# A change to a kernel

A Trainium2 kernel in raw Bass. Each change is traced through the code before it is run; then its result is given, and at the end why.

## The inputs

From the reference program:

~~~python
D_MODEL = 1024
BATCH = 1
SEQ = 128
DEPTH = 1
DEC_BATCH = 1
DEC_SEQ = 1024
PAST_LEN = 128
GRID_W = 64
D_MIX = D_MODEL
D_HY = D_MIX // 2
D_ML = D_MIX - D_HY
ML_HEADS = 4
ML_HD = D_ML // ML_HEADS
CHUNK = 128
HY_BANDS = 16
HY_EMB = 2 * HY_BANDS + 1
HY_FFN = 64
HY_DECAY_TARGET = 1e-2
HY_FAST_DECAY_PCT = 0.3
HY_SLOW_DECAY_PCT = 1.5
HY_MIN_DECAY = math.log(HY_DECAY_TARGET) / HY_SLOW_DECAY_PCT
HY_MAX_DECAY = math.log(HY_DECAY_TARGET) / HY_FAST_DECAY_PCT
D_FF = 2816
N_GATES = 4 * ML_HEADS
N_IN = 3 * D_HY + 4 * D_ML + N_GATES
N_MOD = 6 * D_MODEL
EPS = 1e-6
F32 = jnp.float32
kernel_name = 'hyena_mlstm_prefix_diffusion_step'
~~~

The reference program's inputs, by name, type and shape:

~~~text
x_prompt: float32 [1, 128, 1024]
x_sample: float32 [1, 1024, 1024]
state_mlstm_C: float32 [1, 1, 2, 4, 128, 128]
state_mlstm_n: float32 [1, 1, 2, 4, 128]
state_mlstm_m: float32 [1, 1, 2, 4]
c: float32 [1, 1024]
c_ctx: float32 [1024]
ada_w: float32 [1, 1024, 6144]
ada_b: float32 [1, 6144]
norm_mix_w: float32 [1, 1024]
w_in: float32 [1, 1024, 3600]
b_gate: float32 [1, 16]
hy_conv_w: float32 [1, 3, 1536]
hy_conv_b: float32 [1, 1536]
hy_filt_w1: float32 [1, 33, 64]
hy_filt_b1: float32 [1, 64]
hy_filt_w2: float32 [1, 64, 64]
hy_filt_b2: float32 [1, 64]
hy_filt_w3: float32 [1, 64, 64]
hy_filt_b3: float32 [1, 64]
hy_filt_w4: float32 [1, 64, 1024]
hy_freq: float32 [1, 64]
hy_bias: float32 [1, 512]
ml_conv_w: float32 [1, 3, 1024]
ml_conv_b: float32 [1, 1024]
ml_norm_w: float32 [1, 512]
w_out: float32 [1, 1024, 1024]
norm_ffn_w: float32 [1, 1024]
ffn_w_up: float32 [1, 1024, 5632]
ffn_conv_w: float32 [1, 3, 3, 5632]
ffn_conv_b: float32 [1, 5632]
ffn_w_down: float32 [1, 2816, 1024]
final_norm_w: float32 [1024]
~~~

## The kernel

This version passes the check below. Parts that the changes do not touch are left out, as marked.

~~~python
import math
from contextlib import ExitStack
import numpy as np
import concourse.bass as bass
from concourse import mybir
F32 = mybir.dt.float32
F32R = mybir.dt.float32r
ALU = mybir.AluOpType
ACT = mybir.ActivationFunctionType
P = 128
D = 1024
KD = D // P
LS, LP = 1024, 128
T = LS + LP
NB, BW = 3, 384
assert NB * BW == T
DH = 512
CH = DH // P
HEADS, HD = 4, 128
DFF = 2816
JF = DFF // P
QOFF, KOFF, VOFF, OOFF, GOFF = 3 * DH, 4 * DH, 5 * DH, 6 * DH, 7 * DH
W_IN_UNITS = [DH, DH + 256, 2 * DH, 2 * DH + 256, 0, 256] + [QOFF + 256 * i for i in range(8)]
EPS = 1e-6
UNIT = 2048
NT = T // P
ROWS = 64
PK = HEADS * NT
# ... lines 29 to 47 left out
def positions(L):
# ... lines 49 to 53 left out
    deltas = np.abs(lin(dmin, dmax, DH))
    decay = np.exp((-t * deltas[None, :]).astype(np.float64)).astype(np.float32)
    return z, decay
def constants():
    zs, ds = positions(LS)
    zp, dp = positions(LP)
    zT = np.zeros((P, DH + LP))
    zT[0:33] = np.concatenate([zs[0:DH], zp], 0).T
    zT[64:97, 0:DH] = zs[DH:].T
# ... lines 63 to 70 left out
    for kt in range(2):
        rows = slice(P * kt, P * kt + P)
        for a in range(2):
            for r in range(4):
                for b in range(2):
                    fwd_units[kt, :, a, r, b, :] = turn[a][r][rows, P * b:P * b + P].T
# ... lines 77 to 81 left out
    prompt = np.stack([c.T, sn.T, c * (2.0 / 256), sn * (2.0 / 256)], 1).reshape(P, 4 * P)
# ... lines 83 to 111 left out
    def load(self, sp, u, src, view=None):
# ... lines 113 to 131 left out
def load_forward(sp, ring, io, u, at=0):
# ... lines 133 to 138 left out
def load_w_out(sp, ring, io, u, at=0):
    ring.load(sp, at + u, io["w_out"][0, :, 256 * u:256 * u + 256].rearrange("(k p) c -> p k c", p=P), lambda r: cols(r, 256))
def weigh_rows(nc, mem, raw, done):
    for h in range(HEADS):
# ... lines 143 to 225 left out
WT = T + GAP
# ... lines 227 to 236 left out
def project_and_hyena(nc, io, mem, dram, x, h_hi, h_lo, stage, first_memory, last_out):
# ... lines 238 to 241 left out
    with Phase(nc, "hyf") as mid:
        vs = mid.sb("v_spectrum", [P, 8, DH // 2])
        cross = mid.sb("cross", [P, 8, DH // 2])
        ks = mid.sb("k_spectrum", [P, 8, DH // 2])
        v_hi = mid.sb("v_hi", [P, NT, DH], F32R)
        v_lo = mid.sb("v_lo", [P, NT, DH], F32R)
        c_hi = mid.sb("c_hi", [P, UNIT // 2], F32R)
        c_lo = mid.sb("c_lo", [P, UNIT // 2], F32R)
    with Phase(nc, "hyi") as late:
        i_hi = late.sb("i_hi", [P, 2, UNIT], F32R)
        i_lo = late.sb("i_lo", [P, 2, UNIT], F32R)
        y_hi = late.sb("y_hi", [P, 2 * DH], F32R)
        y_lo = late.sb("y_lo", [P, 2 * DH], F32R)
        y_raw = late.sb("y_raw", [P, 2 * DH])
        even = late.sb("even", [P, CH, DH])
        conv_p = late.sb("conv_p", [P, DH])
        value = late.sb("value", [P, T])
        x0 = late.sb("x0", [P, 2, T])
# ... lines 260 to 262 left out
    with Phase(nc, "proj") as ph:
# ... lines 264 to 328 left out
        rows_out = ph.sem("scan_rows_out")
# ... lines 330 to 333 left out
        ends, after, starts = chunks[:, 0:2, :], chunks[:, 2, :], chunks[:, 3, :]
        start, end, wc, m0 = (small[:, i:i + 1] for i in range(4))
        DIRS = (slice(0, PK), slice(64, 64 + PK))
        ROWS_OF = (slice(0, HEADS), slice(32, 32 + HEADS))
        def in_time(a, d):
            return a if d == 0 else a[:, ::-1]
        def packed(row):
            return row.rearrange("h (c t) -> (h c) t", t=P)
# ... lines 342 to 436 left out
        def by_two(a):
            return a[:].rearrange("p a c -> p (a c)").rearrange("p (t c) -> p t c", c=DH)
        blk = ph.block()
        @blk.sync
        def _(sp):
# ... lines 442 to 446 left out
            def store(n):
# ... lines 448 to 450 left out
                if k == "tokens":
# ... lines 452 to 456 left out
                    sp.dma_start(dram[name][3 * b:3 * b + 3, :, off:off + 256].rearrange("t p c -> p t c"),
# ... lines 458 to 467 left out
                dst = dram[k][b % CH]
                sp.dma_start(dst[:, 0:LS], src[:, 0:LS]).then_inc(sem, 16)
                sp.dma_start(dst[:, LS:T], src[:, PROMPT]).then_inc(sem, 16)
            def load_spectrum(kt):
                if kt < 0:
                    sp.wait_ge(gated, CH)
                    sp.dma_start(by_two(ks)[:, 0:2], dram["kt_prompt"]).then_inc(k_in, 16)
                else:
                    sp.wait_ge(folded, kt + 1)
                    sp.dma_start(ks[:], dram["kt"][kt]).then_inc(k_in, 16)
            def store_spectrum(kt):
                sp.wait_ge(folded, kt + 2)
                if kt < 0:
                    sp.dma_start(dram["yp"], by_two(vs)[:, 0:2]).then_inc(spectrum_out, 16)
                else:
                    sp.dma_start(dram["ys"][kt], tiles(kt)[0][:]).then_inc(spectrum_out, 16)
# ... lines 484 to 492 left out
            def load_y(g):
                if g == 0:
                    sp.wait_ge(sums_done, 9)
                    sp.wait_ge(spectrum_out, 16)
                    sp.dma_start(y_raw[:].rearrange("p (t c) -> p t c", c=DH), dram["yp"]).then_inc(y_in, 16)
                    return
                sp.wait_ge(spectrum_out, 16 * 5)
                sp.wait_ge(y_lo_done, g)
                p, c = (g - 1) // CH, (g - 1) % CH
                dst = y_raw[:].rearrange("p (k a c) -> p k a c", k=2, a=4)
                for kt in range(2):
                    src = dram["ys"][2 * kt + c // 2]
                    sp.dma_start(dst[:, kt], src[:, 4 * p:4 * p + 4, (c % 2) * P:(c % 2 + 1) * P]).then_inc(y_in, 16)
            def load_block(c):
                if c:
                    sp.wait_ge(finished, c)
                if c >= 2:
                    sp.wait_ge(y_out, 16 * (c - 1))
                for n in (hv_items[c], x0_items[c]):
                    s = count(n, *STORED) - 1
                    sp.wait_ge(stored[s % ST], 32 * (s // ST + 1))
                sp.dma_start(value[:], dram["hv"][c]).then_inc(v_in, 16)
                sp.dma_start(x0[:, c % 2, :], dram["x0"][c]).then_inc(v_in, 16)
            def store_block(c):
                if c >= CH:
                    return
                sp.wait_ge(finished, c + 1)
                sp.dma_start(dram["y"][c], x0[:, c % 2, :]).then_inc(y_out, 16)
            def gate_transfers(n):
                if n == 3:
                    sp.wait_ge(evac, count(2, "gates", "tokens"))
                    for i in range(2):
                        for d in range(2):
                            p0 = 64 * i + 32 * d
                            sp.dma_start(dram["gate_rows"][i, d], mem["gates"][p0:p0 + HEADS, :]).then_inc(gates_out, 16)
                if n == 22:
                    sp.wait_ge(gates_out, 64)
                    sp.wait_ge(rows_clear, 3)
                    for i, dst in enumerate((gi, gf)):
                        for d in range(2):
                            sp.dma_start(dst[DIRS[d], :], packed(dram["gate_rows"][i, d])).then_inc(gates_in, 16)
                    for d in range(2):
                        sp.dma_start(m0[ROWS_OF[d], :], io["state_mlstm_m"][0, 0, d].rearrange("(h o) -> h o", o=1)).then_inc(m0_in, 16)
                if n == 26:
                    sp.wait_ge(gate_max, 1)
                    for d in range(2):
                        last = (P - 1) * (1 - d)
                        for i, src in enumerate((g_max, g_b)):
                            sp.dma_start(dram["chunk_ends"][i, d].rearrange("(p o) -> p o", o=1), src[DIRS[d], last:last + 1])\
                              .then_inc(ends_out, 16)
                    sp.wait_ge(ends_out, 64)
                    for d in range(2):
                        for i in range(2):
                            sp.dma_start(ends[ROWS_OF[d], i, :], dram["chunk_ends"][i, d].rearrange("(h c) -> h c", c=NT))\
                              .then_inc(ends_in, 16)
                if n == 28:
                    sp.wait_ge(starts_made, 1)
                    for d in range(2):
                        sp.dma_start(dram["chunk_starts"][d].rearrange("(h c) -> h c", c=NT), starts[ROWS_OF[d], :])\
                          .then_inc(starts_out, 16)
                    sp.wait_ge(starts_out, 32)
                    for d in range(2):
                        sp.dma_start(start[DIRS[d], :], dram["chunk_starts"][d].rearrange("(p o) -> p o", o=1)).then_inc(starts_in, 16)
                if n == 31:
# ... lines 557 to 563 stand in the diff
                sp.wait_ge(c_lo_done, max(1, h - 1))
                half = slice(UNIT // 2 * ((h - 1) % 2), UNIT // 2 * ((h - 1) % 2) + UNIT // 2)
                sp.dma_start(constant_raw(h), io["k_fwd"][(h - 1) // 4][:, half]).then_inc(c_in[constant_kind(h)], 16)
            for n in range(len(items)):
                u = items[n][2]
                if n in (13, 15):
                    load_constants(5 if n == 13 else 6)
                if n == first_item(u):
                    if u + 2 < len(units):
                        weights_ready(sp, u + 1)
                        c0 = units[u + 2]
                        sp.dma_start(cols(raw(u + 2), 256), io["w_in"][0, :, c0:c0 + 256].rearrange("(k p) c -> p k c", p=P))\
                          .then_inc(loaded, 16)
                if n == 4:
                    sp.dma_start(constant_raw(0), io["k_prompt"]).then_inc(c_in[0], 16)
                if n == 9:
                    load_spectrum(-1)
                if n == 10:
                    load_constants(1)
                    load_constants(2)
                if n in (11, 19):
                    store_spectrum((n - 13) // 2)
                if n == 11:
                    load_spectrum(0)
                if n == 19:
                    load_inverse(0)
                    load_y(0)
                if n in (21, 22):
                    load_inverse(n - 20)
                if 21 <= n <= 28:
                    load_y(n - 20)
                if n == 27:
                    weights_ready(sp, 13)
                    sp.wait_ge(i_lo_done, 3)
                    for i in range(2):
                        sp.dma_start(cols(mem["w_raw"][:, i, :], 256), io["w_out"][0, :, 256 * i:256 * i + 256]
                                     .rearrange("(k p) c -> p k c", p=P)).then_inc(w_out_in, 16)
                if n > 26:
                    store_block(n - 27)
                if 26 <= n < 30:
                    load_block(n - 26)
                gate_transfers(n)
                if kind(n) in STORED:
                    store(n)
                if n in (13, 15, 17):
                    kt = (n - 13) // 2
                    store_spectrum(kt)
                    load_spectrum(kt + 1)
            sp.wait_ge(rows_out, 16 * 6)
            sp.wait_ge(w_out_in, 32)
            sp.wait_ge(y_out, 16 * CH)
            total = count(len(items) - 1, *STORED) - ST
            for i in range(ST):
                sp.wait_ge(stored[i], 32 * ((total - i + ST - 1) // ST))
        @blk.gpsimd
        def _(pool):
            nc.gpsimd.memset(gw[:], 0.0).then_inc(gw_zero, 1)
            nc.gpsimd.memset(gb[:], 0.0).then_inc(gw_zero, 1)
            def split_unit_lo(u):
                pool.wait_ge(w_hi_done, u)
                dst = mem["w_lo"][:, split_at(u), :]
                nc.gpsimd.tensor_tensor(dst, raw(u), mem["w_hi"][:, split_at(u), :].bitcast(F32), ALU.subtract)\
                  .then_inc(w_lo_done, 1)
            for n in range(CHUNKS):
                if lo_splitter(n) == "pool":
                    split_chunk_lo(nc.gpsimd, n)
                if n == 18:
                    split_unit_lo(1)
            pool.wait_ge(gw_hi, 1)
            nc.gpsimd.tensor_tensor(gl[:], gw[:], gh[:].bitcast(F32), ALU.subtract).then_inc(gw_lo, 1)
            def split_constants_lo(h):
                pool.wait_ge(c_hi_done, h + 1)
                n = constant_width(h)
                nc.gpsimd.tensor_tensor(c_lo[:, 0:n], constant_raw(h), c_hi[:, 0:n].bitcast(F32), ALU.subtract).then_inc(c_lo_done, 1)
            def constants_between(n, i):
                what, r = part_at(n, i)
                if what == "prompt":
                    split_constants_lo(1)
                if what == "sums" and r < 7:
                    split_constants_lo(r + 2)
            for n in range(len(items)):
                u = items[n][2]
                if n == 10:
                    split_constants_lo(0)
                constants_between(n, 0)
                if n == 21:
                    pool.wait_ge(sums_done, 9)
                    for a in (gi, gf, small):
                        nc.gpsimd.memset(a[:], 0.0).then_inc(rows_clear, 1)
                if kind(n) == "k":
                    pool.wait_ge(silued, count(n, "q", "k"))
                    nc.gpsimd.tensor_scalar(stage_of(n), stage_of(n), HD ** -0.5, 0.0, ALU.mult, ALU.add).then_inc(scaled, 1)
                if n == last_item(u) and u + 2 < len(units):
                    split_unit_lo(u + 2)
                constants_between(n, 2)
            pool.wait_ge(w_out_hi, 1)
            nc.gpsimd.tensor_tensor(mem["w_lo"][:, 1, :], mem["w_raw"][:, 1, :], mem["w_hi"][:, 1, :].bitcast(F32), ALU.subtract)
        @blk.tensor
        def _(pe):
            def norm_chunk(n):
                g, k = n // KD, n % KD
                if n >= 2:
                    pe.wait_ge(full_done, n - 1)
                for i, t in enumerate(GROUPS[g]):
                    last = nc.tensor.transpose(ps[:, 6 + n % 2, i * P:(i + 1) * P], x[:, t, k * P:(k + 1) * P], mem["ident"][:])
                last.then_inc(turned, 1)
            def block_pieces(n, w_hi, w_lo, pieces, chunks):
                out = product_at(n)
                return product(nc, [out[:, a:z] for a, z in pieces], w_hi, w_lo, lambda k, i: h_hi[:, k, pieces[i][0]:pieces[i][1]],
                               lambda k, i: h_lo[:, k, pieces[i][0]:pieces[i][1]], chunks,
                               first=chunks[0] == 0, last=chunks[-1] == KD - 1)
            def weights(n):
# ... lines 676 to 704 left out
            def sums(h):
# ... lines 706 to 718 left out
                on = slice(half * (DH // 2), (half + 1) * (DH // 2))
                for i in range(2):
                    for q in range(2):
                        r = residue(sine, i, q)
                        last = product(nc, [ps[:, 6 + i, q * (DH // 2):(q + 1) * (DH // 2)]], lambda t: ch[:, 2 * r + t, :],
# ... lines 724 to 726 left out
            def transform_back(g):
# ... lines 728 to 736 left out
                if g == 0:
                    yh, yl = (a[:].rearrange("p (t c) -> p t c", c=DH) for a in (y_hi, y_lo))
# ... lines 739 to 792 left out
        def _(act):
# ... lines 794 to 881 left out
            for n in range(len(items)):
# ... lines 883 to 894 left out
                if k == "gates":
                    out = product_at(n)
                    nc.scalar.activation(mem["gates"][:, 0:LS], out[:, 0:LS], ACT.Identity, bias=gb[:, 0:1])
                    nc.scalar.activation(mem["gates"][:, LS:T], out[:, PROMPT], ACT.Identity, bias=gb[:, 0:1]).then_inc(evac, 1)
# ... lines 899 to 922 left out
        def _(dve):
# ... lines 924 to 997 left out
            def finish(c):
# ... lines 999 to 1006 left out
                step.do(stt(out=value[:, LS:T], in0=conv_p[:, c * P:(c + 1) * P], scalar=gain_p, in1=value[:, LS:T],
# ... lines 1008 to 1044 left out
            def gate_parts(n):
# ... lines 1046 to 1051 left out
                if n == 25:
# ... lines 1053 to 1058 left out
                    for d, on in enumerate(DIRS):
# ... lines 1060 to 1062 left out
                    for d, on in enumerate(DIRS):
# ... lines 1064 to 1080 left out
                if n == 29:
# ... lines 1082 to 1085 left out
                    for d, on in enumerate(DIRS):
# ... lines 1087 to 1122 left out
FW = DH + LP
def modulation_and_taps(nc, io, mem, k_hi, k_lo):
# ... lines 1125 to 1128 left out
    with Phase(nc, "filt") as ph:
# ... lines 1130 to 1134 left out
        w4 = ph.sb("w4", [P, 2 * DH])
        w4_pm = ph.sb("w4_pm", [P, 2, DH])
# ... lines 1137 to 1141 left out
        summed = ph.sb("summed", [P, 2, 2, DH])
        largest = ph.sb("largest", [P, DH])
        decay = ph.sb("decay", [P, 2, DH])
        size = ph.sb("size", [P, 2, 2, DH])
        arg, turns = (size[:].rearrange("p a b c -> p (a b c)")[:, i * FW:(i + 1) * FW] for i in range(2))
        absum = ph.sb("absum", [P, 2, DH])
# ... lines 1148 to 1151 left out
        rows_in = ph.sem("rows_in")
# ... lines 1153 to 1206 left out
        def positions_of(j):
            if j == NT - 1:
                return 0, slice(DH, FW)
# ... lines 1210 to 1215 left out
        def _(sp):
# ... lines 1217 to 1228 left out
            for p in range(PARTS):
# ... lines 1230 to 1236 left out
                if p == 2:
                    sp.wait_ge(zeroed, 1)
                    for dst, src in loads:
                        sp.dma_start(dst, src).then_inc(rows_in, 16)
# ... lines 1241 to 1243 left out
        def _(pool):
# ... lines 1245 to 1248 left out
            a, b = w4[:, 0:DH], w4[:, DH:2 * DH]
# ... lines 1250 to 1263 left out
        def _(pe):
# ... lines 1265 to 1301 left out
            for layer in range(1, 3):
                mlp_layer(layer)
                if layer == 2:
                    pe.wait_ge(rows_in, 16 * n_rows)
# ... lines 1306 to 1462 left out
def filter_spectra(nc, io, mem, dram, x_hi, x_lo, norm, stage):
    STEPS4 = [(kt, half) for kt in range(2) for half in range(2)]
    HC2 = DH // 2
    with Phase(nc, "kt") as ph:
# ... lines 1467 to 1479 left out
        prompt = stage[:, 0, 0:2 * DH].rearrange("p (a c) -> p a c", a=2)
# ... lines 1481 to 1487 left out
        def _(sp):
# ... lines 1489 to 1494 left out
            sp.dma_start(dram["kt_prompt"], prompt).then_inc(prompt_out, 16)
            for n in range(4):
                sp.wait_ge(spec_done, n + 1)
                sp.dma_start(dram["kt"][n], spec[:, n % 2]).then_inc(spec_out[n % 2], 16)
# ... lines 1499 to 1538 left out
            ring.split_hi(act, 2)
            for g in range(12):
                n = g // 3
                act.wait_ge(full, g + 2)
                if n and g % 3 == 0:
                    act.wait_ge(spec_done, n)
                if n and g % 3 == 2:
                    act.wait_ge(read, g - 2)
                nc.scalar.activation(low_part(g).rearrange("p a c -> p (a c)"), pair(g)[:, 1, :], ACT.Copy).then_inc(odd, 1)
                if g == 7:
                    ring.split_hi(act, 3)
                if g % 3 == 2:
                    if n >= 2:
                        norm.take_root(act, n - 2)
                    if n >= 1:
                        norm.squares(act, n - 1)
            norm.take_root(act, 2)
        @blk.vector
        def _(dve):
            step = Chain(dve, step_sem)
            tt = nc.vector.tensor_tensor
            dve.wait_ge(full, 1)
            nc.vector.tensor_copy(prompt, pair(2)).then_inc(prompt_read, 1)
            for g in range(12):
                n = g // 3
                bank, low = pair(g)[:, 0, :].rearrange("p (a c) -> p a c", c=HC2), low_part(g)
                dve.wait_ge(odd, g + 1)
                if g % 3 < 2:
                    m = g % 3
                    step.do(tt(parts[:, 4 * m:4 * m + 2, :], bank, low, ALU.add))
                    tt(low[:, m, :], bank[:, m, :], low[:, m, :], ALU.subtract).then_inc(read, 1)
                    continue
                tt(parts[:, 3:7:3, :], bank, low, ALU.subtract).then_inc(read, 1)
                dve.wait_ge(read, g + 1)
                if n >= 2:
                    dve.wait_ge(spec_out[n % 2], 16)
                butterflies(step, tt, spec[:, n % 2], parts)
                dve.sem_inc(spec_done, 1)
                if n >= 2:
                    norm.scale(dve, n - 2)
                if n >= 1:
                    norm.mean(dve, n - 1)
            norm.scale(dve, 2)
G_SRC, G_FLOOR, G_STATE = range(3)
def chunk_units():
    units = [(0, 8, 0, True), (1, 8, 0, True)]
    for j in range(8):
        units += [(0, j, 1, j < 7), (1, 7 - j, 1, j < 7)]
    return units
def phase_mixer(nc, io, mem, dram, x, mean_sq, last_out):
    with Phase(nc, "mlstm") as outer:
        hacc = outer.sb("h", [P, NT, HEADS, HD])
        C = outer.sb("C", [P, 2, 8, HD + 1])
        sum_sq = outer.sb("sum_sq", [P, NT, HEADS])
        parts_in = {c: outer.sem(f"output_parts_in{c}") for c in range(NT)}
        chunk_scan(nc, io, mem, dram, x, hacc, C, sum_sq, parts_in, last_out)
        mixer_output(nc, io, mem, dram, x, hacc, C, sum_sq, parts_in, mean_sq)
def chunk_scan(nc, io, mem, dram, x, hacc, C, sum_sq, parts_in, last_out):
    ps = mem["psum"]
    units = chunk_units()
    N = len(units)
# ... lines 1600 to 1606 stand in the diff
            order.append(un[1])
    first_unit = {c: min(n for n, un in enumerate(units) if un[1] == c) for c in order}
    second_unit = {c: max(n for n, un in enumerate(units) if un[1] == c) for c in order}
    def is_first(n):
        return first_unit[units[n][1]] == n
    def updates_before(n):
        return sum(1 for i in ups if i < n)
    def updates_upto_same(n):
        d, c, s, _ = units[n]
        last = [i for i in ups if i < n and units[i][0] == d and units[i][2] == s]
        return updates_before(last[-1]) + 1 if last else 0
    with Phase(nc, "scan") as ph:
        mask = ph.sb("mask", [P, 2, P])
        col = ph.sb("col", [P, 3, P])
        wcb = ph.sb("wcb", [P, P])
        q, k = x[:, 0:HC, :], x[:, HC:KD, :]
        kn = ph.sb("k_tok", [P, NT, HC, HD])
        v = ph.sb("v", [P, NT, HC, HD + 1])
        c_rows = ph.sb("c_rows", [P, 8, HD])
        n_rows = ph.sb("n_rows", [8, HD])
        spread = ph.sb("rows_spread", [P, RB, 2, HC, P])
        top = ph.sb("top", [P, 2, HC, P])
        dec = ph.sb("decay", [P, 2, HC, P])
        prob = ph.sb("prob", [P, 2, HC, P])
        qw = ph.sb("weighted_q", [P, 2, HC, P])
        wv = ph.sb("weighted_v", [P, 2, HC, E])
        den = ph.sb("den", [P, 2, HC])
        first_exp = ph.sb("first_exp", [P, 1])
        square = ph.sb("square", [P, HC, HD])
        squared = ph.sem("squared")
        w_out_hi = ph.sem("w_out_hi")
        mask_in = ph.sem("mask_in")
        chunk_in = [ph.sem(f"keys_and_queries_in{c}") for c in range(NT)]
        v_in = [ph.sem(f"values_in{c}") for c in range(NT)]
        c_in = ph.sem("state_in")
        cleared = ph.sem("state_cleared")
        ones_set = ph.sem("ones_set")
        col_turned = ph.sem("gate_columns_transposed")
        col_done = ph.sem("gate_columns_copied")
        k_turned = ph.sem("keys_transposed")
        k_copied = ph.sem("keys_copied")
        c_turned = ph.sem("state_transposed")
        c_copied = ph.sem("state_copied")
        rows_in = [ph.sem(f"rows_in{i}") for i in range(RB)]
        score = ph.sem("scores_done")
        top_done = ph.sem("top_done")
        dec_done = ph.sem("decay_done")
        prob_done = ph.sem("prob_done")
        qw_done = ph.sem("weighted_q_done")
        wv_done = ph.sem("weighted_v_done")
        num_done = ph.sem("numerators_done")
        den_done = ph.sem("denominators_done")
        state_mm = ph.sem("state_product_done")
        state_done = ph.sem("state_updated")
        set_done = ph.sem("h_set")
        add_done = ph.sem("h_added")
        step_sem = ph.sem("dve_step")
        B_S, B_N, B_C = 0, 2, 6
        blk = ph.block()
        def heads(bank):
            return ps[:, bank, :].rearrange("p (h d) -> p h d", h=HC)
        def wide(bank, h):
            return ps[:, bank + h // 2, (h % 2) * E:(h % 2) * E + E]
        def at_heads(a, d, c):
            return a[:, 64 * d + c:64 * d + c + 3 * NT + 1:NT]
        def wait_out(eng, n):
            if is_first(n):
                eng.wait_ge(set_done, sum(is_first(i) for i in range(n + 1)))
            else:
                eng.wait_ge(add_done, sum(not is_first(i) for i in range(n + 1)))
        def keys_before(n):
            return sum(1 for c in order if first_unit[c] <= n)
        @blk.sync
        def _(sp):
            def load_chunk(c):
                tok = slice(c * P, (c + 1) * P)
                sp.dma_start(k[:, :, tok], dram["k"][:, :, tok].rearrange("h p t -> p h t")).then_inc(chunk_in[c], 16)
                sp.dma_start(q[:, :, tok], dram["q"][:, :, tok].rearrange("h p t -> p h t")).then_inc(chunk_in[c], 16)
                sp.dma_start(v[:, c, :, 0:HD], dram["v"][c].rearrange("p (h d) -> p h d", h=HEADS)).then_inc(v_in[c], 16)
            def load_rows(n):
                d, c, s, up = units[n]
# ... lines 1688 to 1696 stand in the diff
            load_rows(1)
            sp.dma_start(c_rows[:], io["state_mlstm_C"][0, 0].rearrange("d h e k -> e (d h) k")).then_inc(c_in, 16)
            sp.dma_start(n_rows[:], io["state_mlstm_n"][0, 0].rearrange("d h k -> (d h) k")).then_inc(c_in, 16)
            load_chunk(order[1])
            load_rows(2)
            load_chunk(order[2])
            def load_parts(c):
                tok = slice(c * P, (c + 1) * P)
                sp.wait_ge(score, second_unit[c] + 1)
                sp.wait_ge(qw_done, second_unit[c] + 1)
                sp.dma_start(q[:, :, tok], dram["y"][0:CH, :, tok].rearrange("k p t -> p k t")).then_inc(parts_in[c], 16)
                sp.dma_start(k[:, :, tok], dram["o"][c].rearrange("p (h d) -> p h d", h=HC)).then_inc(parts_in[c], 16)
            sp.wait_ge(last_out, 64)
            for n in range(3, N + 3):
                if n < len(order):
                    load_chunk(order[n])
                if n < N:
                    load_rows(n)
                for c in order:
                    if second_unit[c] == n - 3:
                        load_parts(c)
        @blk.tensor
        def _(pe):
            def scores(n):
                d, c, s, up = units[n]
                tok = slice(c * P, (c + 1) * P)
                pe.wait_ge(chunk_in[c], 32)
                if n >= 2:
                    pe.wait_ge(prob_done, n - 1)
                if n >= 1:
                    pe.wait_ge(k_copied, keys_before(n - 1))
                for h in range(HC):
                    ins = nc.tensor.matmul(heads(B_S + n % 2)[:, h, :], k[:, h, tok], q[:, h, tok], start=True, stop=True)
                ins.then_inc(score, 1)
            def turn_keys(c, bank):
                pe.wait_ge(chunk_in[c], 32)
                for h in range(HC):
                    ins = nc.tensor.transpose(heads(bank)[:, h, :], k[:, h, c * P:(c + 1) * P], mem["ident"][:])
                ins.then_inc(k_turned, 1)
            for i, src in enumerate((0, 1, 2)):
                nc.tensor.transpose(ps[:, 2, i * P:(i + 1) * P], mem["gates"][:, src * P:(src + 1) * P], mem["ident"][:])
            nc.tensor.matmul(ps[:, 2, 3 * P:4 * P], mem["ones"][:], mem["gates"][:, 3 * P:4 * P], start=True, stop=True)\
              .then_inc(col_turned, 1)
            def turn_state():
                pe.wait_ge(c_in, 32)
                for i in range(8):
                    nc.tensor.transpose(ps[:, B_C + i // 4, (i % 4) * P:(i % 4 + 1) * P], c_rows[:, i, :], mem["ident"][:])
                nc.tensor.transpose(ps[:, 5, 0:8], n_rows[:], mem["ident"][0:8, 0:8]).then_inc(c_turned, 1)
            scores(0)
            turn_keys(order[0], 1)
            for n in range(N):
                d, c, s, up = units[n]
                num = B_N + 2 * (n % 2)
                if n + 1 < N:
                    scores(n + 1)
                pe.wait_ge(prob_done, n + 1)
                if n + 1 < N and n >= 1 and is_first(n + 1):
                    turn_keys(units[n + 1][1], B_S + n % 2)
                if n == 0:
                    pe.wait_ge(col_done, 1)
                    pe.wait_ge(ones_set, 1)
                    pe.wait_ge(cleared, 1)
                if n >= 2:
                    wait_out(pe, n - 2)
                pe.wait_ge(qw_done, n + 1)
                if updates_upto_same(n):
                    pe.wait_ge(state_done, updates_upto_same(n))
                pe.wait_ge(v_in[c], 16)
                for h in range(HC):
                    nc.tensor.matmul(wide(num, h), prob[:, n % 2, h, :], v[:, c, h, :], start=True, stop=False)
                    ins = nc.tensor.matmul(wide(num, h), qw[:, n % 2, h, :], C[:, s, 4 * d + h, :], start=False, stop=True)
                ins.then_inc(num_done, 1)
                if n == 0:
                    turn_state()
                    pe.wait_ge(c_copied, 3)
                if up:
                    j = updates_before(n)
                    pe.wait_ge(wv_done, j + 1)
                    pe.wait_ge(k_copied, keys_before(n))
                    if j >= 1:
                        pe.wait_ge(state_done, j)
                    for h in range(HC):
                        ins = nc.tensor.matmul(wide(B_C, h), kn[:, c, h, :], wv[:, j % 2, h, :], start=True, stop=True)
                    ins.then_inc(state_mm, 1)
        @blk.gpsimd
# ... lines 1782 to 1788 stand in the diff
                                        mask[:, d, :].unsqueeze(1).broadcast_to([P, HC, P]), ALU.add).then_inc(top_done, 1)
            nc.gpsimd.memset(v[:, :, :, HD:HD + 1], 1.0).then_inc(ones_set, 1)
            nc.gpsimd.memset(C[:, 0], 0.0).then_inc(cleared, 1)
            pool.wait_ge(mask_in, 16)
            masked(0)
            masked(1)
            pool.wait_ge(col_done, 1)
            for n in range(N):
                d, c, s, up = units[n]
                if n + 1 < N and n >= 1:
                    masked(n + 1)
                if n >= 2:
                    pool.wait_ge(num_done, n - 1)
                pool.wait_ge(chunk_in[c], 32)
                nc.gpsimd.tensor_tensor(qw[:, n % 2], q[:, :, c * P:(c + 1) * P], spread[:, n % RB, 1], ALU.mult)\
                  .then_inc(qw_done, 1)
                if up:
                    j = updates_before(n)
                    if j >= 2:
                        pool.wait_ge(state_mm, j - 1)
                    if n == 0:
                        pool.wait_ge(ones_set, 1)
                    pool.wait_ge(v_in[c], 16)
                    w = at_heads(col[:, G_STATE, :], d, c).unsqueeze(2).broadcast_to([P, HC, E])
                    nc.gpsimd.tensor_tensor(wv[:, j % 2], v[:, c], w, ALU.mult).then_inc(wv_done, 1)
            pool.wait_ge(w_out_hi, 1)
            nc.gpsimd.tensor_tensor(mem["w_lo"][:, 0, :], mem["w_raw"][:, 0, :], mem["w_hi"][:, 0, :].bitcast(F32), ALU.subtract)
        @blk.scalar
        def _(act):
            def copy_keys(i):
                act.wait_ge(k_turned, i + 1)
                c = order[i]
                bank = 1 if i == 0 else B_S + (first_unit[c] - 1) % 2
                nc.scalar.activation(kn[:, c], heads(bank), ACT.Copy).then_inc(k_copied, 1)
            def squares(n):
                c = units[n][1]
                if second_unit[c] == n:
                    wait_out(act, n)
                    for h in range(HC):
                        nc.scalar.activation(square[:, h, :], hacc[:, c, h, :], ACT.Square, accum_out=sum_sq[:, c, h:h + 1])\
                          .then_inc(squared, 1)
                    act.wait_ge(squared, HC * (1 + sum(1 for m in second_unit.values() if m < n)))
            def decays(n):
                act.wait_ge(top_done, n + 1)
                if n >= 2:
                    act.wait_ge(prob_done, n - 1)
                d, c, s, up = units[n]
                for h in range(HC):
                    r = 64 * d + NT * h + c
                    ins = nc.scalar.activation(dec[:, n % 2, h, :], top[:, n % 2, h, :], ACT.Exp, scale=-1.0,
                                               bias=col[:, G_SRC, r:r + 1])
                ins.then_inc(dec_done, 1)
            def set_h(n):
                act.wait_ge(den_done, n + 1)
                num = B_N + 2 * (n % 2)
                for h in range(HC):
                    ins = nc.scalar.activation(hacc[:, units[n][1], h, :], wide(num, h)[:, 0:HD], ACT.Copy,
                                               scale=den[:, n % 2, h:h + 1])
                ins.then_inc(set_done, 1)
            nc.scalar.activation(first_exp[:], mem["ones"][:, 0:1], ACT.Exp)
# ... lines 1849 to 1869 left out
        def _(dve):
# ... lines 1871 to 1884 left out
            for n in range(N):
# ... lines 1886 to 1891 left out
                if up:
                    j, r0 = updates_before(n), 4 * d
                    dve.wait_ge(state_mm, j + 1)
                    for h in range(HC):
# ... lines 1896 to 1913 left out
                for h in range(HC):
# ... lines 1915 to 1918 left out
def mixer_output(nc, io, mem, dram, x, hacc, C, ss, parts_in, mean_sq):
    ps = mem["psum"]
    HC = HEADS
# ... lines 1922 to 1924 left out
    y_raw, o = x[:, 0:HC, :], x[:, HC:KD, :]
    with Phase(nc, "mixer") as ph:
        full = ph.sem("product_done")
        ring = WeightRing(nc, ph, mem, lambda u: (full, 2 * (u + 1)), ahead=2)
        y_hi = ph.sb("y_hi", [P, KD, T], F32R)
        y_lo = ph.sb("y_lo", [P, KD, T], F32R)
        sum_sq = ph.sb("sum_sq", [P, T])
        square = ph.sb("square", [P, T])
# ... lines 1933 to 1983 left out
        def _(pe):
            def turn_chunk(t):
# ... lines 1986 to 1988 left out
                for h in range(HC):
# ... lines 1990 to 2012 left out
            for i in range(2):
                for h in range(HC):
# ... lines 2015 to 2048 left out
        def _(act):
            def hyena_hi(k):
                nc.scalar.activation(y_hi[:, k, :], y_raw[:, k, :], ACT.Copy).then_inc(hy_hi, 1)
            def mlstm_hi(t):
                act.wait_ge(turned, t + 1)
                nc.scalar.activation(y_hi[:, HC:KD, chunk_at(t)], ps[:, 6 + t % 2, :].rearrange("p (h t) -> p h t", t=P), ACT.Copy)\
# ... lines 2055 to 2110 left out
        def _(dve):
# ... lines 2112 to 2116 left out
            def gate(t):
                c = order[t]
                dve.wait_ge(parts_in[c], 32)
                for h in range(HC):
# ... lines 2121 to 2123 left out
            def mlstm_lo(t):
                dve.wait_ge(ml_hi, t + 1)
                tt(y_lo[:, HC:KD, chunk_at(t)], ps[:, 6 + t % 2, :].rearrange("p (h t) -> p h t", t=P),
                   y_hi[:, HC:KD, chunk_at(t)].bitcast(F32), ALU.subtract).then_inc(ml_lo, 1)
# ... lines 2128 to 2171 left out
def add_gated(nc, ps_slot, x, gate):
# ... lines 2173 to 2176 left out
    return stt(out=x[:, LS:T], in0=ps_slot[:, 2, 256:BW], scalar=gate[:, 1:2], in1=x[:, LS:T], op0=ALU.mult, op1=ALU.add)
def feed_forward(nc, io, mem, x, token_mean, h_hi, h_lo):
# ... lines 2179 to 2182 left out
    PIECES = ((0, 320), (320, 832), (832, T))
# ... lines 2184 to 2186 left out
    with Phase(nc, "mlp") as ph:
        acc_a = ph.sb("acc_a", [P, 2, T])
        acc_v = mem["w_raw"][:, 1, 0:T]
        g_hi = ph.sb("g_hi", [P, 4, T], F32R)
        g_lo = ph.sb("g_lo", [P, 4, T], F32R)
# ... lines 2192 to 2305 left out
        def product_at(n):
            a = 3 * 512 * (n % 2) + LEAD
            return flat[:, a:a + T]
# ... lines 2309 to 2323 left out
        def _(sp):
# ... lines 2325 to 2327 left out
            sp.dma_start(norm_w, io["final_norm_w"].rearrange("(o c) -> o c", o=1).broadcast_to([P, D])).then_inc(norm_w_in, 16)
# ... lines 2329 to 2433 left out
        def _(dve):
            stt = nc.vector.scalar_tensor_tensor
            steps = [0]
            def tap(i, loc, acc, t, before):
# ... lines 2438 to 2454 left out
                if dy == 0:
                    out = acc[:, LS + c0:T - max(0, dx)]
                    if dx > 0:
                        dve.wait_ge(tap_done, done - 1)
                    stt(out=out, in0=up_at[:, LS + c0 + dx:T - max(0, dx) + dx], scalar=weight(i, loc, t), in1=out,
# ... lines 2460 to 2554 left out
        def _(pe):
# ... lines 2556 to 2571 left out
            def spread(p):
# ... lines 2573 to 2579 left out
                                           start=True, stop=True)
                ins.then_inc(spread_done, 1)
            def down_third(m, wh, wl, gh, gl, c, chunks):
                _, b = down_place(m)
                if m >= 2:
                    pe.wait_ge(added, m - 1)
                product(nc, [ps[:, 6 + m % 2, 0:BW]], lambda k: wh[:, k, c:c + P], lambda k: wl[:, k, c:c + P],
                        lambda k, _: gh[:, k, b * BW:(b + 1) * BW], lambda k, _: gl[:, k, b * BW:(b + 1) * BW],
                        chunks).then_inc(down_done, 1)
            def pair_downs(pair):
                pe.wait_ge(g_lo_done, 4 * pair + 4)
                for half in range(2):
                    u = unit("d", pair, half)
                    ready(u)
                    wh, wl = cols(w_hi[:, u % 2, :], 512), cols(w_lo[:, u % 2, :], 512)
                    for n in range(THIRDS // 2):
                        down_third(THIRDS * pair + THIRDS // 2 * half + n, wh, wl, g_hi, g_lo, P * (n // 3), range(4))
            spread(0)
            spread(1)
            for n in range(CHUNKS):
                wait_h_lo(pe, n)
                for loc in range(2):
                    up_product(0, loc, PIECES[n // KD:n // KD + 1], [n % KD])
                if n == KD - 1:
                    spread(2)
            for i in range(STEPS):
                if i:
                    up_product(i, 0)
                    up_product(i, 1)
                if has_downs(i):
                    pair_downs(i // 2 - 1)
                up_product(i, 2)
                up_product(i, 3)
            pair_downs(PAIRS - 1)
            u = unit("e", 0)
            ready(u)
            pe.wait_ge(g_lo_done, 2 * STEPS)
            wh, wl = cols(w_hi[:, u % 2, :], D), cols(w_lo[:, u % 2, :], D)
            for n in range(THIRDS):
                down_third(FIRST + n, wh, wl, h_hi, h_lo, P * (n % KD), range(2))
                for t in range(NT):
                    if tile_after(t) == FIRST + n:
                        pe.wait_ge(added, FIRST + KD * (t // 3 + 1))
                        if t >= 3:
                            pe.wait_ge(scaled, t - 2)
                        for k in range(KD):
                            last = nc.tensor.transpose(tile_banks(t)[:, k // 4, (k % 4) * P:(k % 4 + 1) * P],
                                                       x[:, k, t * P:(t + 1) * P], mem["ident"][:])
                        last.then_inc(turned, 1)
OUTS = [("y_prompt", (1, LP, D)), ("y_sample", (1, LS, D)), ("new_C", (1, 1, 2, HEADS, HD, HD)),
        ("new_n", (1, 1, 2, HEADS, HD)), ("new_m", (1, 1, 2, HEADS))]
def build(nc, io):
    with ExitStack() as ctx:
        def sb(name, shape, dt=F32):
            return ctx.enter_context(nc.sbuf_tensor(name, shape, dt))
        mem = {"psum": ctx.enter_context(nc.psum_tensor("psum", [P, 8, 512], F32)),
               "par": sb("par", [P, NPAR]), "mod": sb("mod", [P, 48, 2]),
               "gain_mix": sb("gain_mix", [P, KD, 2]), "gain_ffn": sb("gain_ffn", [P, KD, 2]),
               "ident": sb("ident", [P, P]), "ones": sb("ones", [P, P]),
               "filter_gain": sb("filter_gain", [P, 2 * CH]),
               "w_raw": sb("w_raw", [P, 2, UNIT]), "w_hi": sb("w_hi", [P, 2, UNIT], F32R),
# ... lines 2641 to 2647 stand in the diff
            @blk.vector
            def _(dve):
                nc.vector.memset(mem["ones"][:], 1.0)
        with ExitStack() as early:
            front = early.enter_context(Phase(nc, "front"))
            last_out = front.sem("last_gates_out")
            with Phase(nc, "head") as head:
                big_hi, big_lo = (head.sb(n, [P, KD * HT], F32R) for n in ("big_hi", "big_lo"))
                k_hi, k_lo = (b[:, 0:KD * T].rearrange("p (i t c) -> p i t c", i=2, t=NT) for b in (big_hi, big_lo))
                h_hi, h_lo = (b[:].rearrange("p (k t) -> p k t", k=KD) for b in (big_hi, big_lo))
                modulation_and_taps(nc, io, mem, k_hi, k_lo)
                mem["gates"] = front.sb("gates", [P, T], side="right")
                stage = head.sb("stage", [P, 2, WT], side="right")
                with Phase(nc, "rownorm") as ph:
                    norm = RowNorm(nc, io, ph)
                    filter_spectra(nc, io, mem, dram, k_hi, k_lo, norm, stage)
                    first_memory = project_memory(nc, ph)
                project_and_hyena(nc, io, mem, dram, norm.x, h_hi, h_lo, stage, first_memory, last_out)
            with Phase(nc, "tail") as outer:
                x = outer.sb("x", [P, KD, T])
                mean_sq = outer.sb("mean_sq", [P, NT])
                phase_mixer(nc, io, mem, dram, x, mean_sq, last_out)
                early.close()
                with Phase(nc, "ffn") as mid:
                    h_hi = mid.sb("h_hi", [P, KD, T], F32R)
                    h_lo = mid.sb("h_lo", [P, KD, T], F32R)
                    feed_forward(nc, io, mem, x, mean_sq, h_hi, h_lo)
        Phase.cleared.close()
        Phase.cleared = None
def kernel(**inputs):
    import concourse.bacc as bacc
    from concourse.bass_utils import run_bass_kernel_spmd
    nc = bacc.Bacc("TRN2", target_bir_lowering=False, num_devices=1)
    arrays = {n: np.ascontiguousarray(a) for n, a in inputs.items()}
    arrays.update(constants())
    io = {n: nc.dram_tensor(n, a.shape, F32, kind="ExternalInput").ap() for n, a in arrays.items()}
    for n, shape in OUTS:
        io[n] = nc.dram_tensor(n, shape, F32, kind="ExternalOutput").ap()
    build(nc, io)
    r = run_bass_kernel_spmd(nc, [arrays], core_ids=[0])
    return tuple(np.asarray(r.results[0][n]) for n, _ in OUTS)
~~~

## The check

Each version is built for the chip and then run in the instruction-level simulator with its race detector on. The run must end, and the outputs must be finite and agree with the reference within bounds. A version can fail by a data race, a semaphore race, a deadlock, NaN or inf, wrong values, a read of memory that it has not written, or a refusal by the build. The simulator fills memory that was never written with NaN and refuses most reads of bytes that still belong to an earlier tile.

## Change 1, to the kernel above

~~~diff
--- before.py
+++ after.py
@@ -557,7 +557,9 @@
                     sp.wait_ge(gate_exp, 4)
                     for i, src in enumerate((g_top, g_inter)):
                         for d in range(2):
-                            sp.dma_start(packed(dram["scan_rows"][i, HEADS * d:HEADS * d + HEADS, :]), src[DIRS[d], :]).then_inc(rows_out, 16)
+                            for h in range(HEADS):
+                                p0 = DIRS[d].start + NT * h
+                                sp.dma_start(dram["scan_rows"][d, :, i, h, :], src[p0:p0 + NT, :]).then_inc(rows_out, 16)
                     for d in range(2):
                         sp.dma_start(io["new_m"][0, 0, d].rearrange("(h o) -> h o", o=1), after[ROWS_OF[d], NT - 1:NT]).then_inc(rows_out, 16)
             def load_constants(h):
@@ -1600,7 +1602,7 @@
     ups = [n for n, un in enumerate(units) if un[3]]
     HC = HEADS
     E = HD + 1
-    RB = 3
+    RB = 4
     order = []
     for un in units:
         if un[1] not in order:
@@ -1688,9 +1690,8 @@
                 if n >= RB:
                     sp.wait_ge(top_done, n - RB + 1)
                     sp.wait_ge(qw_done, n - RB + 1)
-                for i in range(2):
-                    src = dram["scan_rows"][i:i + 1, HC * d:HC * d + HC, c * P:(c + 1) * P]
-                    sp.dma_start(spread[:, n % RB, i], src.broadcast_to([P, HC, P])).then_inc(rows_in[n % RB], 16)
+                src = dram["scan_rows"][d, c:c + 1].rearrange("o i h t -> o (i h t)").broadcast_to([P, 2 * HC * P])
+                sp.dma_start(spread[:, n % RB].rearrange("p i h t -> p (i h t)"), src).then_inc(rows_in[n % RB], 16)
             load_rows(0)
             sp.dma_start(mask[:], io["k_mask"]).then_inc(mask_in, 16)
             load_chunk(order[0])
@@ -1782,7 +1783,7 @@
         def _(pool):
             def masked(n):
                 d, c, s, up = units[n]
-                pool.wait_ge(rows_in[n % RB], 32 * (n // RB + 1))
+                pool.wait_ge(rows_in[n % RB], 16 * (n // RB + 1))
                 if n >= 2:
                     pool.wait_ge(dec_done, n - 1)
                 nc.gpsimd.tensor_tensor(top[:, n % 2], spread[:, n % RB, 0],
@@ -2641,7 +2642,7 @@
                "w_lo": sb("w_lo", [P, 2, UNIT], F32R)}
         dram = {n: nc.dram_tensor(f"scratch_{n}", shape, F32).ap() for n, shape in dict(
             x0=(CH, P, T), hv=(CH, P, T), q=(CH, P, T), k=(CH, P, T),
-            v=(NT, P, DH), o=(NT, P, DH), y=(KD, P, T), scan_rows=(2, 2 * HEADS, T),
+            v=(NT, P, DH), o=(NT, P, DH), y=(KD, P, T), scan_rows=(2, NT, 2, HEADS, P),
             kt=(4, P, 8, DH // 2), kt_prompt=(P, 2, DH), ys=(4, P, 8, DH // 2), yp=(P, 2, DH), gate_rows=(2, 2, HEADS, T), chunk_ends=(2, 2, PK), chunk_starts=(2, PK)).items()}
         with Phase(nc, "init") as ph:
             blk = ph.block()
~~~

### Trace

1. Hunks in order.
 - Gate transfers at `n == 31`: each `scan_rows` store becomes four, one per head. It touches DRAM `scan_rows`, partitions of `g_top` and `g_inter`, and semaphore `rows_out`.
 - `RB` goes from 3 to 4. It touches `spread`, the list `rows_in`, and every `n % RB`.
 - `load_rows`: two broadcast loads become one. It touches `spread[:, n % RB]` and `rows_in[n % RB]`.
 - `masked`: the wait goes from 32 to 16 per trip.
 - `scan_rows` shape goes from (2, 8, 1152) to (2, 9, 2, 4, 128).

2. Store shapes and addresses. `p0 = DIRS[d].start + NT * h` gives 0, 9, 18, 27 for d=0 and 64, 73, 82, 91 for d=1. `src[p0:p0 + NT, :]` is [9, 128]. `packed` uses "(h c) t", so partition 9h+c of a direction is head h, chunk c. The destination `scan_rows[d, :, i, h, :]` is [9, 128], with chunk outermost and a row step of 1024 elements. Shapes match, and the last dim is contiguous. Over i, d and h, the 16 stores cover 16 × 9 × 128 = 18432 elements, which equals 2·9·2·4·128. Every element is written once under the new layout.

3. Load shapes. `scan_rows[d, c:c+1]` is [1, 2, 4, 128], contiguous, flattened to [1, 1024] and broadcast to [128, 1024]. The destination `spread[:, n % RB]` is [128, 2, 4, 128], flattened to [128, 1024]. Index i=0 still holds `g_top` for `masked`, and i=1 holds `g_inter` for the product into `qw`. Values land as before.

4. Does the new `rows_in` count match? One DMA per load adds 16. Unit 0 uses slot 0 and waits 16·1. Unit 4 uses slot 0 and waits 32, unit 9 uses slot 1 and waits 48, and unit 17 (the last, N = 18) uses slot 1 and waits 16·5 = 80; slot 1 receives units 1, 5, 9, 13 and 17, which is 80. The reuse guard `sp.wait_ge(top_done, n - RB + 1)` at n=4 needs 1, so unit 0's read of part 0 is done; `qw_done` at 1 covers part 1. Two loads of one slot are never in flight together, because the later waits for a Pool product that followed the earlier load's wait. This count is exact.

5. Space. `spread` grows from 12288 to 16384 bytes per partition. Visible live tiles in the scan: x 36864, hacc 18432, C 8256, kn 18432, v 18576, spread 16384, four tiles of 4096, wv 4128, c_rows and n_rows 4608, the three weight buffers 49152, gates 4608, and small ones of about 7 KB. That is near 203,000 bytes plus `par`, whose width `NPAR` is on a line left out. About 208 KiB (212992 bytes) is usable by the Trainium skill's SBUF page, so some 10 KB remains before `par`. No sign of overflow. One extra semaphore is taken by `rows_in`.

6. How much does `rows_out` now receive, and who waits? The stores give 2 · 2 · 4 = 16 DMAs, and the `new_m` loop adds two with `.then_inc(rows_out, 16)`. The total is 18 DMAs, or 288. The old code had 4 + 2 = 6, or 96. The wait at the end of the sync program is `sp.wait_ge(rows_out, 16 * 6)`. It stands outside every hunk, so it still asks for 96.

7. Can 96 be reached before all 18 have landed? All 18 are issued in a row by SP at `n == 31`, with no wait among them. On the Trainium skill's DMA page a DMA's increment is made of per-engine completions, some written at once when fewer than 16 engines are used, and completion is not FIFO per issuing engine. Each store has outer size 9 on both sides, so k = 9, and 16 − 9 = 7 increments arrive at once per store, without any data landed. Sixteen stores give 112 early increments, already above 96. So the wait can pass on increments from any mixture of the 18, even with no store complete. In the old form 96 was the full total, and only every increment together could meet it.

8. Does another printed wait cover the remaining 192? After `n == 31` the sync program waits on `w_out_in`, `y_out` and `stored[i]`, none of which counts these stores. The transfers feeding `y_out` and `stored` are on the same queue, but they are issued before these stores. No printed line waits on `rows_out` for 288.

9. What follows the wait? The "proj" phase ends and its semaphores can be recycled while up to 192 of the `rows_out` increments are still arriving; the Phase exit code is left out. Later, `load_rows(0)` reads `scan_rows[0, 8:9]`, as unit 0 is (0, 8, 0, True). That DRAM read is on SP with no wait on the stores, so it too is unordered against them. It comes later than the wait itself.

10. Other changed neighbours. The stores read `g_top` and `g_inter` after `gate_exp` reaches 4, as before. Partition starts such as 73 are DMA operands, not engine operands, so no quadrant rule applies. `load_rows(3)` now has no guard, correctly, since slot 3 is fresh.

11. Weighing. Layout, the ring of four and the `rows_in` counts hold. The fault is the stale threshold of 96 against 288 issued: certain on every schedule, because the 18 DMAs share one semaphore with nothing between them. It is met at the wait itself, which different increments can satisfy, ahead of the unordered DRAM read of `scan_rows` in the scan phase. The forecast is a semaphore race, with a data race on `scan_rows` as the second reading of the same fault.

Verdict before the run: it fails with a semaphore race (chance of passing: 4 in 100).

### Result

The version failed with a semaphore race.

~~~text
SemaphoreRace: SP (I-1631) waits for semaphore $234 proj_scan_rows_out >= 96, which can be met by SP (I-1606) (incremented it to 16), SP (I-1607) (incremented it to 32), SP (I-1608) (incremented it to 48), SP (I-1609) (incremented it to 64), SP (I-1610) (incremented it to 80), SP (I-1611) (incremented it to 96) and also by SP (I-1618) (incremented it to 208), SP (I-1619) (incremented it to 224), SP (I-1620) (incremented it to 240), SP (I-1621) (incremented it to 256), SP (I-1622) (incremented it to 272), SP (I-1623) (incremented it to 288): on hardware the wait may pass after either.
~~~

## Trying a fix

Steps 6 and 7 found this: I-1606 to I-1611 bring `proj_scan_rows_out` to 96, and I-1618 to I-1623, which end at 288, could stand in for them. The repair has to make `sp.wait_ge(rows_out, 16 * 6)` ask for the whole count, 16 stores plus two of `new_m`, 18 in all.

~~~diff
--- before.py
+++ after.py
@@ -612,5 +612,5 @@
                     store_spectrum(kt)
                     load_spectrum(kt + 1)
-            sp.wait_ge(rows_out, 16 * 6)
+            sp.wait_ge(rows_out, 16 * (4 * HEADS + 2))
             sp.wait_ge(w_out_in, 32)
             sp.wait_ge(y_out, 16 * CH)
~~~

With `HEADS` at 4 the wait asks for 288, which is every increment that `rows_out` receives, so no other set of increments can meet it and `load_rows(0)` follows landed stores. Slot counts of `rows_in` were recounted at 16 per trip and hold. What remains is a second fault hidden so far: space for the fourth slot of `spread`, already past the build, or a left-out line that uses `rows_in` or `scan_rows` in the old form. Chance of passing: 88 in 100.

The patched version passed the check.

The pass confirms that a wait for all 18 increments removes the semaphore race, and the check found no second fault behind it; the patched version was not run on a chip. The patch cures the fault and adds no more order than the old full-total wait gave. It gives up neither an overlap nor any part of the change. No run tested the ring of four or the new layout alone.

## Why change 1 failed

The rule is the detector's: among DMA increments, as here, one that a wait did not count is safe only when it is ordered after the wait, or after the increments that were counted. The twelve transfers that the wait does not count, ten stores and the two of `new_m` where the first six are counted, are issued before the wait. Nothing orders their increments after those of the six: by the Trainium skill's DMA page, completion is not FIFO per issuing engine. Before the change, the wait asked for the full total.

By that page a chip has the hazard too: the wait may pass early, and `load_rows` may then read unlanded `scan_rows` bytes. No run on a chip looked for stale values.

The trace in hindsight. The forecast was right, and by the true cause. Step 6 decided it, with step 7 giving the unordered completion.

Step 9 is false in "with no wait on the stores": SP meets `sp.wait_ge(rows_out, 16 * 6)` in the earlier "proj" phase, before `load_rows(0)`. That wait is present but 192 short, so it still does not order the read after all the stores.

Step 5 left `par` open because `NPAR` is left out, and step 9 left the Phase exit open. The pass of the patched version bears out the layout and the `rows_in` counts of steps 2 to 4 and settles the space of step 5, for the build and simulator only. The second reading, an unordered `scan_rows` read, is gone there too: the full wait precedes that read.

To carry over. When a change alters the number of increments on a semaphore, as by splitting one DMA into several, recount the increments and compare them with every wait on that semaphore, including waits outside the edited hunks. A wait below the total is still sound where each increment that it does not count is ordered after the wait or after the increments that it counts.
